# A change to a kernel

A Trainium2 kernel in Tile for eight cores. Each change is traced through the code before it is run; then its result is given, and at the end why.

## The inputs

From the reference program:

~~~python
D_MODEL = 1024
BATCH = 1
SEQ = 1024
DEPTH = 1
PLE_DIM = 256
D_RNN = 1280
RNN_BLOCKS = 10
RNN_BLOCK_W = D_RNN // RNN_BLOCKS
CONV_W = 4
LRU_C = 8.0
HEAD_DIM = 128
HEADS_PER_GROUP = 4
ATTN_PATTERNS = ((128, 1), (512, 4), (2048, 16))
N_GROUPS = len(ATTN_PATTERNS)
ATT_W = HEADS_PER_GROUP * HEAD_DIM
QKV_W = N_GROUPS * 3 * ATT_W
N_BRANCH = 2
N_IN = 2 * D_RNN + QKV_W + ATT_W + N_BRANCH * D_MODEL
ROPE_THETA = 10000.0
EPS = 1e-6
OFF_Z_RNN = D_RNN
OFF_QKV = 2 * D_RNN
OFF_Z_ATT = OFF_QKV + QKV_W
OFF_GATES = OFF_Z_ATT + ATT_W
kernel_name = "hybrid_rglru_dilated_attn_block"
_drawn_inputs = setup_float32
def setup_float32(seed: int = 0) -> dict:
    key = jax.random.key(0)
    ks = jax.random.split(key, 24)
    f32 = jnp.float32
    def nrm(k, shape, scale):
        return jax.random.normal(k, shape, f32) * scale
    u = jax.random.uniform(ks[9], (DEPTH, D_RNN), f32, minval=0.9, maxval=0.999)
    return {
        "x": nrm(ks[0], (BATCH, SEQ, D_MODEL), 1.0),
        "p": nrm(ks[1], (DEPTH, BATCH, SEQ, PLE_DIM), 1.0),
        "norm_mix": 1.0 + nrm(ks[2], (DEPTH, D_MODEL), 0.02),
        "w_in": nrm(ks[3], (DEPTH, D_MODEL, N_IN), D_MODEL ** -0.5),
        "b_in": nrm(ks[4], (DEPTH, N_IN), 0.01),
        "conv_w": nrm(ks[5], (DEPTH, CONV_W, D_RNN), CONV_W ** -0.5),
        "conv_b": nrm(ks[6], (DEPTH, D_RNN), 0.01),
        "w_rg_a": nrm(ks[7], (DEPTH, RNN_BLOCKS, RNN_BLOCK_W, RNN_BLOCK_W), RNN_BLOCK_W ** -0.5),
        "b_rg_a": nrm(ks[8], (DEPTH, D_RNN), 0.01),
        "w_rg_x": nrm(ks[10], (DEPTH, RNN_BLOCKS, RNN_BLOCK_W, RNN_BLOCK_W), RNN_BLOCK_W ** -0.5),
        "b_rg_x": nrm(ks[11], (DEPTH, D_RNN), 0.01),
        "lru_lambda": jnp.log(u) - jnp.log1p(-u),
        "q_norm": 1.0 + nrm(ks[12], (DEPTH, N_GROUPS, HEAD_DIM), 0.02),
        "k_norm": 1.0 + nrm(ks[13], (DEPTH, N_GROUPS, HEAD_DIM), 0.02),
        "w_o_rnn": nrm(ks[14], (DEPTH, D_RNN, D_MODEL), D_RNN ** -0.5),
        "w_o_att": nrm(ks[15], (DEPTH, ATT_W, D_MODEL), ATT_W ** -0.5),
        "w_out": nrm(ks[16], (DEPTH, D_MODEL, D_MODEL), D_MODEL ** -0.5),
        "norm_ple": 1.0 + nrm(ks[17], (DEPTH, D_MODEL), 0.02),
        "w_ple_gate": nrm(ks[18], (DEPTH, D_MODEL, D_MODEL), D_MODEL ** -0.5),
        "b_ple_gate": nrm(ks[19], (DEPTH, D_MODEL), 0.01),
        "w_ple": nrm(ks[20], (DEPTH, PLE_DIM, D_MODEL), PLE_DIM ** -0.5),
    }
def setup_float32(seed=0):
    import zlib
    import numpy as np
    out = dict(_drawn_inputs(seed))
    spreads = {}
    factors = {'norm_mix': 8.0,
     'b_in': 8.0,
     'conv_b': 24.238,
     'b_rg_a': 64.0,
     'b_rg_x': 64.0,
     'q_norm': 8.0,
     'k_norm': 8.0,
     'norm_ple': 64.0,
     'b_ple_gate': 64.0,
     'p': 3.089,
     'w_ple_gate': 4.625,
     'w_ple': 3.092}
    for name, (base, spread) in spreads.items():
        noise = np.random.default_rng([zlib.crc32(name.encode()), seed]).standard_normal(out[name].shape)
        drawn = base * np.exp(spread * noise) if base else spread * noise
        out[name] = __import__('jax').numpy.asarray(drawn.astype(out[name].dtype))
    for name, factor in factors.items():
        out[name] = (out[name] * factor).astype(out[name].dtype)
    return out
def setup_inputs():
    return {k: jnp.asarray(v).astype(jnp.bfloat16) for k, v in setup_float32(0).items()}
~~~

## The kernel

This version passes the check below. Parts that the changes do not touch are left out, as marked.

~~~python
import numpy as np
import ml_dtypes
from concourse import mybir, bass
from concourse.libnrt import CoreAddress, get_dma_mask_from_physical
from concourse.replica_groups import logical_to_physical_core_id
BF = mybir.dt.bfloat16
FH = mybir.dt.float16
F32 = mybir.dt.float32
ALU = mybir.AluOpType
ACTF = mybir.ActivationFunctionType
AX = mybir.AxisListType
GROUP = [list(range(8))]
OFF_QKV = 2560
OFF_ZA = OFF_QKV + 4608
OFF_G = OFF_ZA + 512
NEG = -1e30
SCALE = 128.0 ** -0.5
EPS = 1e-6
def input_shard_spec():
    return {"p": (None, None, ("core_a", "core_b", "hbm"), None)}
def _tables():
    bf = ml_dtypes.bfloat16
    pos = np.arange(1024, dtype=np.float64)
    inv = 10000.0 ** (-np.arange(0, 128, 2, dtype=np.float64) / 128)
    ang = pos[None, :] * inv[:, None]
    cs = np.zeros((2, 128, 2, 1024), np.float16)
    for s in range(2):
# ... lines 28 to 31 left out
    mk = np.zeros((2, 128, 2048), np.float32)
    i = np.arange(128)[:, None]
    for s in range(2):
        for rho in range(2):
            c = np.arange(384)[None, :]
            uq = 2 * i + rho
            uk = c - 128
            own = (uk <= uq) & (uk >= uq - 64)
            if s == 0:
                oth = (uk <= uq - 1) & (uk >= uq - 64)
            else:
                oth = (uk <= uq) & (uk >= uq - 63)
            mk[s, :, rho * 768:rho * 768 + 384] = np.where(own, 0, NEG)
            mk[s, :, rho * 768 + 384:rho * 768 + 768] = np.roll(np.where(oth, 0, NEG), -128, axis=1)
        j = np.arange(128)[None, :]
        mk[s, :, 1536:1664] = np.where(j >= i, 0, NEG)
        mk[s, :, 1664:1792] = np.where(j <= i, 0, NEG)
# ... lines 49 to 53 left out
    for c in range(8):
        h = c // 2
        A = [c, 8, 9, 10 + c, 18, 19]
# ... lines 57 to 69 left out
    cc = np.zeros((8, 128, 20), np.float32)
    for c in range(8):
        cc[c, :, 0] = 0.0 if c == 0 else 1.0
        cc[c, :, 1] = 0.5 if c == 0 else 0.0
        for e in range(8):
            cc[c, :, 2 + e] = 1.0 if e < c else 0.0
            cc[c, :, 10 + e] = 0.0 if e < c else 1.0
    idt = np.zeros((128, 3, 128), np.float32)
    idt[:, 0] = np.eye(128)
# ... lines 79 to 83 left out
def chip_of(arm):
    me = arm.logical % 8
    return me, [logical_to_physical_core_id(arm.logical - me + r, arm.node_id_4) for r in range(8)]
def kernel(tc, ins, outs):
    with tc.manual_schedule(engines={mybir.EngineType.Activation, mybir.EngineType.PE, mybir.EngineType.DVE}):
        _body(tc, ins, outs)
def _body(tc, ins, outs):
# ... lines 91 to 103 left out
    w_in = ins["w_in"][0].rearrange("(k p) n -> p k n", p=128)
    act, dve, pe, pool = nc.scalar, nc.vector, nc.tensor, nc.gpsimd
    def table(i):
        act.add_instruction(mybir.InstLoadActFuncSet(name=nc.get_next_instruction_name(), act_func_set_id=i, ins=[], outs=[]))
    EXP_TANH, LN_EXP = 0, 6
    with tc.tile_pool(name="main", bufs=1) as P, \
            tc.tile_pool(name="psum", bufs=6, space=bass.MemoryType.PSUM) as PS, \
            tc.tile_pool(name="psum2", bufs=2, space=bass.MemoryType.PSUM) as PS2:
        def wt(name, shape=(128, 1024), dt=BF):
            return P.tile(list(shape), dt, name=name, tag="w2k", bufs=25)
        def bank(dt=F32):
            return PS.tile([128, 512 if dt == F32 else 1024], dt, name="bank", tag="bank")
        idt = P.tile([128, 2, 128], FH, name="idt")
        act.dma_start(out=idt[:], in_=idt_d[:, 0:2, :])
        ident, perm = idt[:, 0], idt[:, 1]
        nm8 = P.tile([8, 128], BF, name="nm8")
        act.dma_start(out=nm8[:], in_=ins["norm_mix"][0].rearrange("(r c) -> r c", c=128))
        onesb = P.tile([128, 128], BF, name="onesb")
        pool.memset(onesb[:], 1.0)
        pA = P.tile([128, 128], BF, name="pA")
        pB = P.tile([128, 128], BF, name="pB")
        pool.memset(pA[:], 0.0)
        pool.memset(pB[:], 0.0)
        epsb = P.tile([128, 2], F32, name="epsb")
        pool.memset(epsb[:, 0:1], EPS)
        pool.memset(epsb[:, 1:2], 1e-18)
        pool.dma_start(out=pB[54:62, :], in_=ins["norm_ple"][0].rearrange("(r c) -> r c", c=128))
        sel = P.tile([128, 2, 64], BF, name="sel")
        table(LN_EXP)
        xs = []
        xr_d = x.rearrange("(u two) d -> two u d", two=2)
        def wcols(name, col, hold=None):
            t = wt(name)
            if hold is not None:
                hold.memset(t[:, 0:1], 0.0)
            nc.sync.dma_start(out=t[:].rearrange("p (k n) -> p k n", k=8), in_=w_in[:, :, bass.ds(col, 128)])
            return t[:].rearrange("p (k n) -> p k n", k=8)
        def wqkv(g, j, hold=None):
            return wcols(f"w_{g}_{j}", OFF_QKV + g * 1536 + j * 512 + hh * 128, hold)
        W = {}
        def load_x(t):
            xt = wt(f"x{t}")
            src = xr_d[bass.ds(s if t < 4 else so, 1), 128 * (t % 4):128 * (t % 4) + 128, :]
            nc.sync.dma_start(out=xt[:], in_=src.rearrange("o u d -> u (o d)"))
            xs.append(xt)
        for t in range(4):
            load_x(t)
# ... lines 151 to 156 left out
        for nm, o, n in (("conv_b", 0, 10), ("b_rg_a", 10, 10), ("b_rg_x", 20, 10), ("lru_lambda", 30, 10)):
            pool.dma_start(out=pB[o:o + n, :], in_=ins[nm][0].rearrange("(r c) -> r c", c=128))
        pool.dma_start(out=pB[40:43, :], in_=ins["q_norm"][0])
        pool.dma_start(out=pB[43:46, :], in_=ins["k_norm"][0])
        cc = P.tile([128, 20], F32, name="cc")
        act.dma_start(out=cc[:], in_=cc_d[bass.ds(pid, 1)].rearrange("o p a -> p (o a)"))
        cs = P.tile([128, 2, 1024], FH, name="cs")
        nc.sync.dma_start(out=cs[:], in_=cs_d[bass.ds(s, 1)].rearrange("o p a b -> p (o a) b"))
        def t1k(name, dt=FH):
            return P.tile([128, 512], dt, name=name, tag="t_" + name, bufs=2)
        def r4(name):
            return P.tile([128, 1024], F32, name=name, tag="r4", bufs=5)
        def r2(name):
            return P.tile([128, 1028], FH, name=name, tag="r2", bufs=7)
        nmx = P.tile([128, 8], F32, name="nmx")
        pc = P.tile([128, 64], F32, name="pc")
        ph = P.tile([128, 64], F32, name="ph")
        hnT = P.tile([128, 2, 8, 256], FH, name="hnT", tag="hnT")
        hnO = P.tile([128, 2, 8, 256], FH, name="hnO", tag="hnO")
        ssq = P.tile([128, 8], F32, name="ssq")
        rst = P.tile([128, 8], F32, name="rst")
        def square(t, eng):
            junk = P.tile([128, 2560], FH, name="junk", tag="S", bufs=2)
            if eng is act:
                act.activation(junk[:, 0:1024], xs[t][:], ACTF.Square, accum_out=ssq[:, t:t + 1])
            else:
                dve.scalar_tensor_tensor(out=junk[:, 0:1024], in0=xs[t][:], scalar=1.0, in1=xs[t][:],
                                         op0=ALU.mult, op1=ALU.mult, accum_out=ssq[:, t:t + 1])
        def rstd_pair(t0, n=2):
            act.activation(rst[:, t0:t0 + n], ssq[:, t0:t0 + n], ACTF.Ln, scale=1.0 / 1024, bias=epsb[:, 0:1])
            act.activation(rst[:, t0:t0 + n], rst[:, t0:t0 + n], ACTF.Exp, scale=-0.5)
        def evac_hn(k, src, o, n):
            dst = hnT[:, o // 256, k, :]
            if k % 2 == 0:
                dve.tensor_scalar(out=dst, in0=src, scalar1=nmx[:, k:k + 1], scalar2=None, op0=ALU.mult)
            else:
                act.activation(dst, src, ACTF.Copy, scale=nmx[:, k:k + 1])
        late = {}
        own = [hnT[:, :, k, :] for k in range(8)]
        oth = [hnO[:, :, k, :] for k in range(8)]
        def proj(w, rhs, n=512):
            ps = bank()
            for k in range(8):
                pe.matmul(ps[:, 0:n].rearrange("p (a b) -> p a b", a=2), lhsT=w[:, k, :], rhs=rhs[k], start=(k == 0), stop=(k == 7))
            return ps
        ident8 = P.tile([8, 8], BF, name="ident8")
        dve.tensor_copy(out=ident8[:], in_=ident[0:8, 0:8])
        warm = PS2.tile([128, 512], F32, name="po", tag="po")
        for i in range(72):
            if i == 64:
                ps = bank(BF)
                pe.transpose(ps[:, 0:8], nm8[:], ident8[:])
            pe.matmul(warm[:, 0:128], lhsT=onesb[:], rhs=onesb[:], start=True, stop=True)
        tbk = [bank() for j in range(6)] + [PS2.tile([128, 512], F32, name="po", tag="po") for j in range(2)]
        def pair_bank(k, t):
            o = 256 * (k % 2)
            return tbk[4 * (t // 2) + k // 2], o
        def diag(t):
            if t % 4 == 0:
                late["dg"] = t1k("tb")
            dgx = late["dg"][:, 128 * (t % 4):128 * (t % 4) + 128]
            dve.tensor_scalar(out=dgx, in0=ident, scalar1=rst[:, t:t + 1], scalar2=None, op0=ALU.mult)
            def mm(k, ps, o=128 * (t % 4)):
                pe.matmul(ps[:, o:o + 128], lhsT=xs[t][:, 128 * k:128 * k + 128], rhs=dgx, start=True, stop=True)
            late[t] = mm
        square(0, act)
        square(1, dve)
        rstd_pair(0)
        diag(0)
        diag(1)
        dve.tensor_copy(out=nmx[:], in_=ps[:, 0:8])
        square(2, act)
        square(3, dve)
        rstd_pair(2, 1)
        def tile_t(t):
            for k in range(8):
                ps, o = pair_bank(k, t)
                late[t](k, ps, o + 128 * (t % 2))
        def pair_evac(t0, ks):
            for k in ks:
                ps, o = pair_bank(k, t0)
                evac_hn(k, ps[:, o:o + 256], 128 * t0, 256)
        def xm_mm(ps, c0, ks):
            for k in ks:
                pe.matmul(ps[:, c0:c0 + 256], lhsT=w_xm[:, k, :], rhs=hnT[:, c0 // 256, k, :], start=(k == 0), stop=(k == 7))
        tile_t(0)
        tile_t(1)
        diag(2)
        tile_t(2)
        rstd_pair(3, 1)
        pair_evac(0, range(0, 2))
        diag(3)
        tile_t(3)
        pair_evac(0, range(2, 8))
        ps_xm = bank()
        xm_mm(ps_xm, 0, range(8))
        pair_evac(2, range(8))
        W[0, 2] = wqkv(0, 2, dve)
        rg = P.tile([128, 3, 2, 128], BF, name="rg")
        dve.memset(rg[:, 0:1, 0, 0:1], 0.0)
        dve.memset(rg[:, 1:2, 0, 0:1], 0.0)
        dve.memset(rg[:, 0:1, 1, 0:1], 0.0)
        dve.memset(rg[:, 1:2, 1, 0:1], 0.0)
        for j, nm in enumerate(("w_rg_a", "w_rg_x")):
            nc.sync.dma_start(out=rg[:, 0, j, :], in_=ins[nm][0][bass.ds(pid, 1)].rearrange("o i j -> i (o j)"))
            nc.sync.dma_start(out=rg[:, 1:3, j, :], in_=ins[nm][0][8:10].rearrange("o i j -> i o j"))
        W[1, 1] = wqkv(1, 1)
        w_xe = P.tile([128, 8, 256], BF, name="w_xe")
        dve.memset(w_xe[:, 0:1, 0:1], 0.0)
        nc.sync.dma_start(out=w_xe[:], in_=w_in[:, :, 1024:1280])
        vb = P.tile([128, 3, 128], BF, name="vb")
        dve.memset(vb[:, 0:1, 0:1], 0.0)
        b_in = ins["b_in"][0]
        bvs = b_in[OFF_QKV:OFF_QKV + 4608].rearrange("(o g j n) -> o g j n", o=1, g=3, j=3)[:, :, 2, bass.ds(hh * 128, 128)]
# ... lines 271 to 274 left out
        mk = P.tile([128, 2048], BF, name="mk")
        nc.sync.dma_start(out=mk[:], in_=mk_d[bass.ds(s, 1)].rearrange("o p a -> p (o a)"))
        w_zm = wcols("w_zm", 1280 + pid * 128)
        w_ze = P.tile([128, 8, 256], BF, name="w_ze")
        nc.sync.dma_start(out=w_ze[:], in_=w_in[:, :, 2304:2560])
        w_g = [wcols(f"w_g{j}", OFF_G + 1024 * j + pid * 128) for j in range(2)]
        pin = P.tile([128, 256], BF, name="pin")
        nc.sync.dma_start(out=pin[:], in_=ins["p"][0, 0])
        xm_mm(ps_xm, 256, range(8))
        identb = P.tile([128, 2, 128], BF, name="identb")
        dve.tensor_copy(out=identb[:, 0], in_=ident)
        def params():
            ps = bank()
            pe.matmul(ps[:, 0:64], lhsT=pA[:], rhs=sel[:, 0, :], start=True, stop=False)
            pe.matmul(ps[:, 0:64], lhsT=pB[:], rhs=sel[:, 1, :], start=False, stop=True)
            dve.tensor_copy(out=pc[:], in_=ps[:, 0:64])
            dve.tensor_scalar(out=ph[:], in0=pc[:], scalar1=0.5, scalar2=None, op0=ALU.mult)
            make_pg(0)
        xr = r2("xr")
        dve.memset(xr[:, 0:3], 0.0)
        def x_main(off, rhs):
            ps = ps_xm if off is s else proj(w_xm, rhs)
            if off is s:
                params()
            act.activation(xr[:, bass.ds(off + 3, 512, 2)], ps[:], ACTF.Identity, bias=pc[:, 0:1])
        Ko = P.tile([128, 512], FH, name="K0o")
        Kt = {0: P.tile([128, 512], FH, name="K0"), 1: P.tile([128, 512], FH, name="K1"), 2: P.tile([128, 512], FH, name="K2")}
        Qt = [P.tile([128, 512], FH, name=f"Q{g}") for g in range(3)]
        rqs = P.tile([128, 12], F32, name="rqs")
        pg = P.tile([128, 6, 128], FH, name="pg")
        def make_pg(g):
            for j in range(2):
                dve.tensor_scalar(out=pg[:, 3 * j + g], in0=perm, scalar1=pc[:, 42 + 3 * j + g:43 + 3 * j + g], scalar2=None, op0=ALU.mult)
        class QK:
            def __init__(self, g, j, half, sqe=None):
                self.g, self.j, self.half = g, j, half
                c = 3 * g + j
                ps = proj(W[g, j], own if half == 0 else oth)
                self.raw = raw = t1k("raw")
                self.sq = sq = t1k("sq", BF)
                self.ta = ta = t1k("ta")
                act.activation(raw[:], ps[:], ACTF.Identity, bias=pc[:, 6 + c:7 + c])
                cos = cs[:, 0, 512 * half:512 * half + 512]
                if sqe is act:
                    act.activation(sq[:], ps[:], ACTF.Square, bias=pc[:, 6 + c:7 + c])
                else:
                    pool.tensor_tensor(out=sq[:], in0=raw[:], in1=raw[:], op=ALU.mult)
                pool.tensor_tensor(out=ta[:], in0=raw[:], in1=cos, op=ALU.mult)
            def rot(self):
                g, j, half, raw, sq = self.g, self.j, self.half, self.raw, self.sq
                pr = self.pr = bank()
                pe.matmul(pr[:], lhsT=pg[:, 3 * j + g], rhs=raw[:], start=True, stop=True)
                pq = self.pq = bank()
                if j == 1:
                    pe.matmul(pq[:], lhsT=onesb[:], rhs=sq[:], start=True, stop=True)
                else:
                    for b in range(2):
                        for rho in range(2):
                            i = 2 * b + rho
                            pe.matmul(pq[:, i:i + 1], lhsT=sq[:, 256 * b + rho:256 * b + 256:2], rhs=onesb[:, 0:1], start=True, stop=True)
            def turn(self):
                g, j, half, ta = self.g, self.j, self.half, self.ta
                tb = t1k("tb")
                sin = cs[:, 1, 512 * half:512 * half + 512]
                dve.tensor_tensor(out=tb[:], in0=self.pr[:], in1=sin, op=ALU.mult)
                gain = pc[:, 42 + 3 * j + g:43 + 3 * j + g]
                dve.scalar_tensor_tensor(out=(ta if j == 1 else Qt[g])[:], in0=ta[:], scalar=gain, in1=tb[:], op0=ALU.mult, op1=ALU.add)
            def norm(self):
                g, half, pq = self.g, self.half, self.pq
                if self.j == 1:
                    lk = t1k("lk", F32)
                    self.rk = rk = t1k("rk")
                    act.activation(lk[:], pq[:], ACTF.Ln, scale=1.0 / 128, bias=epsb[:, 0:1])
                    act.activation(rk[:], lk[:], ACTF.Exp, scale=-0.5)
                else:
                    act.activation(rqs[:, 4 * g:4 * g + 4], pq[:, 0:4], ACTF.Ln, scale=1.0 / 128, bias=epsb[:, 0:1])
                    act.activation(rqs[:, 4 * g:4 * g + 4], rqs[:, 4 * g:4 * g + 4], ACTF.Exp, scale=-0.5)
            def key(self):
                dve.tensor_tensor(out=Kt[self.g][:, 512 * self.half:512 * self.half + 512], in0=self.ta[:], in1=self.rk[:], op=ALU.mult)
        V0 = [P.tile([128, 4, 128], FH, name=f"V0{o}") for o in range(2)]
        def v0():
            ps = bank()
            for t in range(4):
                for k in range(8):
                    pe.matmul(ps[:, 128 * t:128 * t + 128], lhsT=hnT[:, t // 2, k, 128 * (t % 2):128 * (t % 2) + 128], rhs=W[0, 2][:, k, :], start=(k == 0), stop=(k == 7))
            def evac():
              dve.tensor_tensor(out=V0[0][:], in0=ps[:].rearrange("p (t n) -> p t n", t=4),
                              in1=vb[:, 0:1].to_broadcast([128, 4, 128]), op=ALU.add)
            return evac
        V12 = P.tile([128, 2, 2, 2, 128], FH, name="V12")
        def v12(g):
            ps = bank()
            for nb in range(2):
                for rho in range(2):
                    i = 2 * nb + rho
                    for k in range(8):
                        pe.matmul(ps[:, 128 * i:128 * i + 128], lhsT=hnT[:, nb, k, rho:rho + 255:2], rhs=W[g, 2][:, k, :], start=(k == 0), stop=(k == 7))
            def evac():
              dve.tensor_tensor(out=V12[:, g - 1].rearrange("p a b n -> p (a b) n"), in0=ps[:].rearrange("p (t n) -> p t n", t=4),
                              in1=vb[:, g:g + 1].to_broadcast([128, 4, 128]), op=ALU.add)
            return evac
        def zhalf(ps, n, col, zb):
            act.activation(zb, ps[:, 0:n], ACTF.Identity, scale=0.5, bias=ph[:, col:col + 1])
        x_main(s, own)
        with tc.collective(replica_groups=GROUP, shared_outs=[hnO[:]], sems=1, stream="half") as ch:
# ... lines 380 to 388 left out
        hno = P.tile([128, 8, 132], FH, name="hno")
# ... lines 390 to 403 left out
        cb = r4("cb")
        act.activation(ca[:], xr[:, 0:1024], ACTF.Identity, scale=pc[:, 18:19], bias=pc[:, 30:31])
        q0.norm()
        dve.scalar_tensor_tensor(out=cb[:], in0=xr[:, 1:1025], scalar=pc[:, 19:20], in1=ca[:], op0=ALU.mult, op1=ALU.add)
# ... lines 408 to 414 left out
        xre = P.tile([128, 2, 132], FH, name="xre")
        for e in range(2):
            ps = proj(w_xe[:, :, 128 * e:128 * e + 128], [hno[:, k, :].rearrange('p (a b) -> p a b', a=2) for k in range(8)], 132)
            act.activation(xre[:, e, :], ps[:, 0:132], ACTF.Identity, bias=pc[:, 1 + e:2 + e])
        dve.tensor_scalar(out=xre[:, :, 0:4], in0=xre[:, :, 0:4], scalar1=cc[:, 0:1], scalar2=None, op0=ALU.mult)
        xce = P.tile([128, 2, 128], FH, name="xce")
        ce = P.tile([128, 10, 128], F32, name="ce", tag="S", bufs=2)[:, 0:4].rearrange("p (a e) t -> p a e t", a=2)
        w = lambda k, e: pc[:, 22 + 2 * k + e:23 + 2 * k + e]
        for e in range(2):
            act.activation(ce[:, 0, e], xre[:, e, 1:129], ACTF.Identity, scale=w(0, e), bias=pc[:, 31 + e:32 + e])
        for k in (1, 2, 3):
            for e in range(2):
                dve.scalar_tensor_tensor(out=xce[:, e] if k == 3 else ce[:, k % 2, e], in0=xre[:, e, 1 + k:129 + k], scalar=w(k, e),
                                         in1=ce[:, 1 - k % 2, e], op0=ALU.mult, op1=ALU.add)
        q1 = QK(1, 0, 0)
# ... lines 430 to 438 left out
        sp = P.tile([128, 4, 3], F32, name="sp")
        act.activation(sp[:, 0], lam, ACTF.Abs)
        act.activation(sp[:, 1], sp[:, 0], ACTF.Exp, scale=-1.0)
        act.activation(sp[:, 2], sp[:, 1], ACTF.Ln, bias=1.0)
        dve.tensor_scalar(out=sp[:, 3], in0=lam, scalar1=-1.0, scalar2=0.0, op0=ALU.mult, op1=ALU.max)
        lsc = P.tile([128, 3, 3], F32, name="lsc")
        dve.tensor_tensor(out=lsc[:, 1], in0=sp[:, 2], in1=sp[:, 3], op=ALU.add)
        dve.tensor_scalar(out=lsc[:, 0], in0=lsc[:, 1], scalar1=-4.0, scalar2=None, op0=ALU.mult)
        dve.tensor_scalar(out=lsc[:, 1], in0=lsc[:, 1], scalar1=4.0, scalar2=None, op0=ALU.mult)
        q1.norm()
        with tc.collective(replica_groups=GROUP, shared_outs=[Ko[:], V0[1][:]], sems=1, stream="pair") as c0:
            for arm in tc.SwitchCoreId([mybir.EngineType.Pool]):
# ... lines 451 to 455 left out
                c0.wait_inc(c0.sems[0], 2 * bin(get_dma_mask_from_physical(chip[me ^ 1], chip[me])).count("1"), acquire=[Ko[:], V0[1][:]])
        table(EXP_TANH)
        Tr = r4("Tr")
        Ti = r2("Ti")
        Tre = P.tile([128, 2, 128], F32, name="Tre")
        Tie = P.tile([128, 2, 128], FH, name="Tie")
        trs = P.tile([128, 2], F32, name="trs")
        rps = {}
        for n in range(2):
            for j in range(2):
                rps[n, j] = bank()
                pe.matmul(rps[n, j][:], lhsT=rg[:, 0, j, :], rhs=xc[:, 512 * n:512 * n + 512], start=True, stop=True)
            act.activation(Tr[:, 512 * n:512 * n + 512], rps[n, 0][:], ACTF.Tanh, scale=0.5, bias=ph[:, 33:34])
            act.activation(Ti[:, 512 * n:512 * n + 512], rps[n, 1][:], ACTF.Tanh, scale=0.5, bias=ph[:, 36:37])
        k2 = QK(2, 1, 0)
        for j in range(2):
# ... lines 472 to 474 left out
            for e in range(2):
                src = ps[:, 128 * e:128 * e + 128]
                bb = ph[:, 34 + 3 * j + e:35 + 3 * j + e]
                act.activation(Tre[:, e] if j == 0 else Tie[:, e], src, ACTF.Tanh, scale=0.5, bias=bb)
        v = r2("v")
        ve = P.tile([128, 2, 128], FH, name="ve")
# ... lines 481 to 486 left out
        a2 = r4("a2")
        act.activation(a[:], Tr[:], ACTF.Exp, scale=lsc[:, 0, 0:1], bias=lsc[:, 0, 0:1])
        act.activation(th[:], Tr[:], ACTF.Tanh, scale=lsc[:, 1, 0:1], bias=lsc[:, 1, 0:1])
        dve.scalar_tensor_tensor(out=ve[:], in0=Tie[:], scalar=1.0, in1=xce[:], op0=ALU.add, op1=ALU.mult)
        v12e = v12(2)
        v12e()
        the = P.tile([128, 2, 128], F32, name="the")
        ae = P.tile([128, 2, 128], F32, name="ae")
        a2e = P.tile([128, 2, 128], F32, name="a2e")
        car = P.tile([128, 4], F32, name="car")
        act.activation(ae[:], Tre[:], ACTF.Exp, scale=-1.0)
        act.activation(the[:], Tre[:], ACTF.Tanh)
        act.activation(car[:, 0:2], trs[:], ACTF.Exp, scale=-1.0)
        dve.tensor_tensor(out=a2e[:], in0=ae[:], in1=ae[:], op=ALU.mult)
        dve.scalar_tensor_tensor(out=a2e[:], in0=a2e[:], scalar=1.0, in1=the[:], op0=ALU.add, op1=ALU.mult)
        q2 = QK(2, 0, 0)
        pool.tensor_tensor(out=a2[:], in0=a[:], in1=a[:], op=ALU.mult)
        k2.rot()
        k2.turn()
        table(LN_EXP)
        zab, zaT = t1k("raw"), t1k("ta")
        ps_za = proj(w_za, own)
# ... lines 509 to 516 left out
        mue = P.tile([128, 2, 128], FH, name="mue")
        act.activation(a2e[:], a2e[:], ACTF.Ln, scale=0.25, bias=epsb[:, 1:2])
        act.activation(mue[:], a2e[:], ACTF.Exp, scale=0.5)
        dve.tensor_scalar(out=mue[:, :, 0:1], in0=mue[:, :, 0:1], scalar1=cc[:, 0:1], scalar2=cc[:, 1:2], op0=ALU.mult, op1=ALU.add)
        dve.tensor_tensor(out=ve[:], in0=ve[:], in1=mue[:], op=ALU.mult)
        he = P.tile([128, 2, 128], F32, name="he")
# ... lines 523 to 525 left out
        cg = P.tile([128, 8, 4], F32, name="cg")
# ... lines 527 to 530 left out
        zat = P.tile([128, 512], FH, name="zat")
        sa = P.tile([128, 8, 64], FH, name="sa")
        ra = P.tile([128, 8, 64], FH, name="ra")
        sav = sa[:].rearrange("p c i -> p (c i)")
        class Tile4:
            def __init__(self, b, rho):
                self.b, self.rho = b, rho
                self.n0 = n0 = 256 if b == 0 else 384
                self.base = base = 0 if b == 0 else 128
                mo = 128 if b == 0 else 0
                n12 = 128 * (b + 1)
                self.qc = qc = slice(256 * b + rho, 256 * b + 256, 2)
                self.S = S = P.tile([128, 1280], F32, name="S", tag="S", bufs=2)
                self.m4 = m4 = P.tile([128, 8], F32, name="m4", tag="m4", bufs=4)
# ... lines 545 to 547 left out
                def mm(ps, po, n, kap, g):
                    pe.matmul(ps[:, po:po + n], lhsT=Qt[g][:, qc], rhs=kap, start=True, stop=True)
                def mask(ps, n, g, m):
                    nonlocal col, idx
                    dve.tensor_tensor_reduce(out=S[:, col:col + n], in0=ps, in1=m, scale=rqs[:, 4 * g + qi:4 * g + qi + 1],
                                             scalar=-3e38, op0=ALU.add, op1=ALU.max, accum_out=m4[:, idx:idx + 1])
                    col += n
                    idx += 1
                ka = [t[:, base:base + n0] for t in (Kt[0], Ko)]
                if b == 0:
# ... lines 558 to 560 left out
                    mask(ps[:, 0:512], 512, 0, mk[:, 768 * rho + 128:768 * rho + 640])
                else:
                    pss = [bank(), bank()]
                    mm(pss[0], 0, 384, ka[0], 0)
# ... lines 565 to 571 left out
                for g in (1, 2):
                    mb = 1536 + 256 * (g - 1) + (128 if b == 0 else 0)
                    mask(ps[:, 256 * (g - 1):256 * (g - 1) + n12], n12, g, mk[:, mb:mb + n12])
                dve.tensor_reduce(out=m4[:, 4:5], in_=m4[:, 0:idx], axis=AX.X, op=ALU.max)
                dve.tensor_scalar(out=m4[:, 5:6], in0=m4[:, 4:5], scalar1=-SCALE, scalar2=None, op0=ALU.mult)
                self.col = col
            def exp(self):
                S, m4, col = self.S, self.m4, self.col
                self.Pt = Pt = P.tile([128, 1280], FH, name="Pt", tag="Pt", bufs=3)
                act.activation(Pt[:, 0:col], S[:, 0:col], ACTF.Exp, scale=SCALE, bias=m4[:, 5:6], accum_out=m4[:, 6:7])
            def diag(self):
                m4 = self.m4
                dve.reciprocal(out=m4[:, 7:8], in_=m4[:, 6:7])
                self.dg = dg = P.tile([128, 128], FH, name="dg", tag="dg", bufs=2)
                dve.tensor_scalar(out=dg[:], in0=ident, scalar1=m4[:, 7:8], scalar2=None, op0=ALU.mult)
            def pt(self):
                nch = self.col // 128
                b, rho, n0, base = self.b, self.rho, self.n0, self.base
                self.PT = PT = P.tile([128, 10, 128], FH, name="PT", tag="PT", bufs=4)
                for c0 in range(0, nch, 4):
                    c1_ = min(nch, c0 + 4)
                    ps = bank()
                    for c in range(c0, c1_):
                        pe.matmul(ps[:, 128 * (c - c0):128 * (c - c0) + 128], lhsT=self.Pt[:, 128 * c:128 * c + 128], rhs=self.dg[:], start=True, stop=True)
                    dst = PT[:, c0:c1_].rearrange("p c q -> p (c q)")
                    act.copy(out=dst, in_=ps[:, 0:128 * (c1_ - c0)])
            def pv(self):
# ... lines 599 to 601 left out
                for o in range(2):
                    for c in ((1, 2, 0) if (b, o) == (1, 1) else range(n0 // 128)):
                        vs.append(V0[o][:, base // 128 + c, :])
                for g in (1, 2):
# ... lines 606 to 608 left out
                po = PS2.tile([128, 512], F32, name="po", tag="po")
# ... lines 610 to 613 left out
        def z_main(off, rhs):
            ps = proj(w_zm, rhs)
            zhalf(ps, 512, 3, zb[:, bass.ds(off, 512, 2)])
        ze = P.tile([128, 2, 2, 128], FH, name="ze")
        snd = P.tile([128, 8, 3, 128], FH, name="snd")
        rcv = P.tile([128, 8, 3, 128], FH, name="rcv")
        def gate(j, off, rhs):
            ps = proj(w_g[j], rhs)
            dst = snd[:, :, 1 + j, bass.ds(off, 64, 2)]
            return lambda: act.activation(dst, ps[:].rearrange("p (c i) -> p c i", c=8), ACTF.Tanh, scale=0.5, bias=ph[:, 16 + j:17 + j])
        z_main(s, own)
        T0 = Tile4(0, 0)
        act.activation(a2[:], a2[:], ACTF.Ln, scale=0.25, bias=epsb[:, 1:2])
        act.activation(mu[:, 0:1024], a2[:], ACTF.Exp, scale=0.5)
        pool.memset(mu[:, 0:1], 0.5)
        pool.tensor_tensor(out=v[:, 0:1024], in0=v[:, 0:1024], in1=mu[:, 0:1024], op=ALU.mult)
        z_main(so, oth)
        T1 = Tile4(0, 1)
        table(EXP_TANH)
        act.activation(zT[:, 0:1024], zb[:, 0:1024], ACTF.Tanh)
        pool.tensor_tensor(out=zT[:, 0:1024], in0=zT[:, 0:1024], in1=zb[:, 0:1024], op=ALU.mult)
        pool.tensor_tensor(out=zb[:, 0:1024], in0=zT[:, 0:1024], in1=zb[:, 0:1024], op=ALU.add)
        for e in range(2):
            ps = proj(w_ze[:, :, 128 * e:128 * e + 128], [hno[:, k, 4:132].rearrange('p (a b) -> p a b', a=2) for k in range(8)], 128)
            dve.tensor_scalar(out=ze[:, 0, e], in0=ps[:, 0:128], scalar1=0.5, scalar2=ph[:, 4 + e:5 + e], op0=ALU.mult, op1=ALU.add)
        ps = bank(BF)
        for k in range(2):
            pe.transpose(ps[:, 128 * k:128 * k + 128], pin[:, 128 * k:128 * k + 128], identb[:, 0])
        pT = P.tile([128, 2, 128], BF, name="pT")
# ... lines 643 to 648 left out
        dve.tensor_tensor_scan(out=hm[:, 0:512], data0=a[:, 0:512], data1=v[:, 0:512], initial=0.0, op0=ALU.mult, op1=ALU.add)
        T0.diag()
        T1.diag()
        dve.tensor_tensor_scan(out=hm[:, 512:1024], data0=a[:, 512:1024], data1=v[:, 512:1024], initial=hm[:, 511:512], op0=ALU.mult, op1=ALU.add)
        g0b()
# ... lines 654 to 662 left out
        T3.exp()
        T2.diag()
        dve.scalar_tensor_tensor(out=zat[:], in0=zaT[:], scalar=1.0, in1=zab[:], op0=ALU.add, op1=ALU.mult)
        g1b = gate(1, so, oth)
        T2.pt()
        g1b()
        with tc.collective(replica_groups=GROUP, shared_outs=[rcv[:]], sems=3) as c2:
            inc = {}
            def send(n):
                inc[n] = c2.remote_dma_broadcast_einops(
                    rcv[:, :, n], snd[:, :, n],
                    remote_sem=c2.sems[n], rearrange="R p S f -> S p R f")
            send(1)
            pool.tensor_tensor(out=snd[:, :, 0], in0=hm[:, 0:1024].rearrange("p (c t) -> p c t", c=8),
                               in1=zb[:, 0:1024].rearrange("p (c t) -> p c t", c=8), op=ALU.mult)
            send(0)
# ... lines 679 to 681 left out
        cp = P.tile([128, 3, 2, 8], F32, name="cp")
        for e in range(2):
            dve.tensor_tensor(out=cp[:, 0, e], in0=cg[:, :, e], in1=cc[:, 2:10], op=ALU.mult)
            dve.tensor_tensor(out=cp[:, 1, e], in0=cg[:, :, 2 + e], in1=cc[:, 2:10], op=ALU.mult)
        for e in range(2):
            dve.tensor_tensor(out=cp[:, 0, e], in0=cp[:, 0, e], in1=cc[:, 10:18], op=ALU.add)
        for e in range(2):
            dve.tensor_tensor_scan(out=cp[:, 2, e], data0=cp[:, 0, e], data1=cp[:, 1, e], initial=0.0, op0=ALU.mult, op1=ALU.add)
        T3.diag()
        dve.scalar_tensor_tensor(out=ze[:, 0], in0=ze[:, 1], scalar=1.0, in1=ze[:, 0], op0=ALU.add, op1=ALU.mult)
        T0.pv()
        T1.pv()
        for e in range(2):
            dve.tensor_tensor_scan(out=he[:, e], data0=ae[:, e], data1=ve[:, e], initial=cp[:, 2, e, 7:8], op0=ALU.mult, op1=ALU.add)
        T3.pt()
        yx = P.tile([128, 2, 128], FH, name="yx")
        dve.tensor_tensor(out=yx[:], in0=he[:], in1=ze[:, 0], op=ALU.mult)
        T2.pv()
        T3.pv()
        with tc.collective(replica_groups=GROUP, shared_outs=[ra[:]], sems=1) as c3:
            inc = c3.remote_dma_broadcast_einops(ra[:], sa[:], remote_sem=c3.sems[0], rearrange="R p S f -> S p R f")
            c3.wait_inc(c3.sems[0], inc, acquire=[ra[:]])
        table(LN_EXP)
        def wrows(name, key, n):
            src = ins[key][0].rearrange("(k p) n -> p k n", p=128)
            r = []
            for k in range(n):
                t = wt(f"{name}{k}")
                nc.sync.dma_start(out=t[:], in_=src[:, k, :])
                r.append(t)
            return r
        w_or = wrows("w_or", "w_o_rnn", 10)
        w_pl = wrows("w_pl", "w_ple", 2)
        w_oa = wrows("w_oa", "w_o_att", 4)
        xres = wt("xres")
        nc.sync.dma_start(out=xres[:], in_=x[bass.ds(pid * 128, 128), :])
        w_ou = wrows("w_ou", "w_out", 8)
        w_pg = wrows("w_pg", "w_ple_gate", 8)
        bpg = P.tile([1, 1024], BF, name="bpg")
        nc.sync.dma_start(out=bpg[:], in_=ins["b_ple_gate"][0:1, :])
        peh = r2("peh")
        def p_half(n):
            ps = bank()
            for k in range(2):
                pe.matmul(ps[:], lhsT=pT[:, k, :], rhs=w_pl[k][:, 512 * n:512 * n + 512], start=(k == 0), stop=(k == 1))
            return ps
        yk = [rcv[:, r, 0] for r in range(8)] + [yx[:, e] for e in range(2)]
        mg = P.tile([128, 8, 128], BF, name="mg", tag="w2k", bufs=25)
        yrs = r4("yrs")
        def rnn_out(q):
            ps = bank()
            for d in range(4):
                dd = 4 * q + d
                for k in (8, 9, 0, 1, 2, 3, 4, 5, 6, 7):
                    pe.matmul(ps[:, 128 * d:128 * d + 128], lhsT=w_or[k][:, 128 * dd:128 * dd + 128], rhs=yk[k], start=(k == 8), stop=(k == 7))
            dve.scalar_tensor_tensor(
                out=yrs[:, 512 * q:512 * q + 512].rearrange("p (d t) -> p d t", d=4),
                in0=rcv[:, 4 * q:4 * q + 4, 1], scalar=1.0,
                in1=ps[:].rearrange("p (d t) -> p d t", d=4), op0=ALU.add, op1=ALU.mult)
        ops = [PS2.tile([128, 512], F32, name="po", tag="po") for n in range(2)]
# ... lines 742 to 750 left out
                out=tmp[:].rearrange("p (d t) -> p d t", d=4),
                in0=rcv[:, 4 * q:4 * q + 4, 2], scalar=1.0,
                in1=ps[:].rearrange("p (d t) -> p d t", d=4), op0=ALU.add, op1=ALU.mult)
            for d in (0, 2):
                dve.tensor_tensor(out=mg[:, 4 * q + d:4 * q + d + 2].rearrange("p d t -> p (d t)"), in0=tmp[:, 128 * d:128 * d + 256],
                                  in1=yrs[:, 512 * q + 128 * d:512 * q + 128 * d + 256], op=ALU.add)
        for q in range(2):
            rnn_out(q)
            att_out(q)
        x1p = r2("x1p")
        fs = P.tile([128, 8], F32, name="fs")
        junk2 = P.tile([128, 2560], FH, name="junk2", tag="S", bufs=2)
        xh = P.tile([128, 1024], FH, name="xh", tag="w2k", bufs=25)
        rnT = P.tile([128, 8, 128], FH, name="rnT", tag="w2k", bufs=25)
        def out_mm(n, ks):
            for k in ks:
                pe.matmul(ops[n][:], lhsT=mg[:, k, :], rhs=w_ou[k][:, 512 * n:512 * n + 512], start=(k == 0), stop=(k == 7))
        gps = [bank() for c in range(4)]
        rms = P.tile([128, 1], FH, name="rms")
        def rms_chain():
            dve.tensor_tensor(out=fs[:, 2:3], in0=fs[:, 0:1], in1=fs[:, 1:2], op=ALU.add)
            act.activation(fs[:, 3:4], fs[:, 2:3], ACTF.Ln, scale=1.0 / 1024, bias=epsb[:, 0:1])
            act.activation(fs[:, 4:5], fs[:, 3:4], ACTF.Exp, scale=0.5)
            act.activation(fs[:, 5:6], fs[:, 3:4], ACTF.Exp, scale=-0.5)
        def to_chan(n):
            dve.scalar_tensor_tensor(out=xh[:, 512 * n:512 * n + 512], in0=ops[n][:], scalar=0.5, in1=xres[:, 512 * n:512 * n + 512], op0=ALU.mult, op1=ALU.add)
            ps = bank(FH)
            for d in range(4):
                k = 4 * n + d
                pe.transpose(ps[:, 128 * d:128 * d + 128], xh[:, 128 * k:128 * k + 128], ident)
            act.activation(junk2[:, 512 * n:512 * n + 512], xh[:, 512 * n:512 * n + 512], ACTF.Square, accum_out=fs[:, n:n + 1])
            if n == 1:
                rms_chain()
            for d in range(4):
                k = 4 * n + d
                dve.tensor_scalar(out=rnT[:, k, :], in0=ps[:, 128 * d:128 * d + 128], scalar1=pc[:, 56 + k:57 + k], scalar2=1.0 / 64, op0=ALU.mult, op1=ALU.mult)
        def gate_mm(c, ks):
            for k in ks:
                pe.matmul(gps[c][:, 0:256], lhsT=rnT[:, k, :], rhs=w_pg[k][:, 256 * c:256 * c + 256], start=(k == 0), stop=False)
        def gate_bias(c):
            pe.matmul(gps[c][:, 0:256], lhsT=rrow[:], rhs=bpg[:, 256 * c:256 * c + 256], start=False, stop=True)
        def x1_sum(n):
            dve.tensor_tensor(out=x1p[:, 512 * n:512 * n + 512], in0=xh[:, 512 * n:512 * n + 512], in1=peh[:, 512 * n:512 * n + 512], op=ALU.add)
        out_mm(0, range(4))
        out_mm(1, range(2))
        out_mm(0, range(4, 8))
        out_mm(1, range(2, 6))
        to_chan(0)
        out_mm(1, range(6, 8))
        gate_mm(0, range(4))
        gate_mm(1, range(4))
        to_chan(1)
        dve.tensor_scalar(out=rms[:], in0=fs[:, 4:5], scalar1=1.0 / 64, scalar2=None, op0=ALU.mult)
        dve.tensor_scalar(out=fs[:, 6:7], in0=fs[:, 5:6], scalar1=32.0, scalar2=None, op0=ALU.mult)
        pps = [p_half(n) for n in range(2)]
        dve.tensor_scalar(out=peh[:, 0:512], in0=pps[0][:], scalar1=0.5, scalar2=None, op0=ALU.mult)
        table(EXP_TANH)
        gate_mm(0, range(4, 8))
        ps = bank()
        pe.matmul(ps[0:1, 0:128], lhsT=rms[:], rhs=ident, start=True, stop=True)
        rrow = P.tile([1, 128], FH, name="rrow")
        dve.tensor_copy(out=rrow[:], in_=ps[0:1, 0:128])
        x1_sum(0)
        gate_mm(1, range(4, 8))
        fin = P.tile([128, 4, 256], BF, name="fin", tag="w2k", bufs=25)
        every = [P.tile([128, 8, 512], BF, name=f"every{n}", tag=t) for n, t in enumerate(("hnT", "hnO"))]
        od = outs[0][0].rearrange("(c t) d -> t c d", t=128)
        def finish(c):
            q, o = 256 * (c % 2), 256 * c
            if c % 2 == 0:
                finish.T, finish.tp = t1k("raw"), t1k("ta")
            T, tp = finish.T[:, q:q + 256], finish.tp[:, q:q + 256]
            act.activation(T, gps[c][:, 0:256], ACTF.Tanh, scale=fs[:, 6:7])
            dve.tensor_tensor(out=tp, in0=T, in1=peh[:, o:o + 256], op=ALU.mult)
            dve.tensor_tensor(out=fin[:, c], in0=tp, in1=x1p[:, o:o + 256], op=ALU.add)
        gate_bias(0)
        finish(0)
        gate_bias(1)
        finish(1)
        act.mul(peh[:, 512:1024], pps[1][:], 0.5)
        x1_sum(1)
        for c in (2, 3):
            gate_mm(c, range(8))
            gate_bias(c)
            finish(c)
        pieces = [(0, 2, 0, 2), (2, 4, 0, 2), (4, 8, 0, 2), (0, 2, 2, 4), (2, 8, 2, 3), (2, 8, 3, 4)]
        with tc.collective(replica_groups=GROUP, shared_outs=[every[0][:], every[1][:]], sems=len(pieces)) as c4:
            def piece_of(core, c):
                return next(i for i, (a, z, c0, c1) in enumerate(pieces) if a <= core < z and c0 <= c < c1)
            for arm in tc.SwitchCoreId([mybir.EngineType.Pool]):
                me, chip = chip_of(arm)
                to = CoreAddress.from_physical(chip[0])
                masks = [get_dma_mask_from_physical(c, chip[0]) for c in chip]
                for c in range(4):
                    q = 256 * (c % 2)
                    c4.remote_dma(every[c // 2][:, me, q:q + 256], fin[:, c], remote_sem=c4.sems[piece_of(me, c)],
                                  pid=to.pnc, routing_id=to.rid, dma_engine_mask=masks[me])
                if me == 0:
                    for i, (a, z, c0, c1) in enumerate(pieces):
                        n, q = c0 // 2, 256 * (c0 % 2)
# ... lines 851 to 857 left out
~~~

## The check

Each version is built for the chip and then run in the instruction-level simulator with its race detector on. The run must end, and the outputs must be finite and agree with the reference within bounds. A version can fail by a data race, a semaphore race, a deadlock, NaN or inf, wrong values, a read of memory that it has not written, or a refusal by the build. The simulator fills memory that was never written with NaN and refuses most reads of bytes that still belong to an earlier tile. Tile gives a tile its slot at its first write; tiles of one tag take their slots in the order in which the code first writes them, while other ready work may be reordered; a deadlock over slots is found when the kernel is built. The race detector takes semaphore waits and drains, with what follows from them, as order. Queue order serves between TensorE's matmuls and transposes, except in the row-tile case below; on another engine it does not order a compute instruction's write after an earlier compute instruction's read, whatever the distance. It also counts as data races, when nothing orders them, two engines on one PSUM bank and 32-partition quadrant, reads included; two matmuls from different row tiles of one tiling mode into one bank and quadrant; and two Pool instructions in which different Q7 cores both read or both write the same 16 partitions, the cores being counted from each operand's start partition. A wait on an engine's compute instruction covers its earlier compute instructions. Most reads of SBUF or PSUM bytes last written under another tensor's name are refused, padding included.

## Change 1, to the kernel above

~~~diff
--- before.py
+++ after.py
@@ -182,12 +182,11 @@
             else:
                 dve.scalar_tensor_tensor(out=junk[:, 0:1024], in0=xs[t][:], scalar=1.0, in1=xs[t][:],
                                          op0=ALU.mult, op1=ALU.mult, accum_out=ssq[:, t:t + 1])
-        def rstd_pair(t0, n=2):
-            act.activation(rst[:, t0:t0 + n], ssq[:, t0:t0 + n], ACTF.Ln, scale=1.0 / 1024, bias=epsb[:, 0:1])
-            act.activation(rst[:, t0:t0 + n], rst[:, t0:t0 + n], ACTF.Exp, scale=-0.5)
+        def rstd(t0, n=1):
+            pool.tensor_scalar(out=rst[:, t0:t0 + n], in0=ssq[:, t0:t0 + n], scalar1=1024 * EPS, scalar2=-0.5, op0=ALU.add, op1=ALU.pow)
         def evac_hn(k, src, o, n):
             dst = hnT[:, o // 256, k, :]
-            if k % 2 == 0:
+            if k in ((2, 5, 7) if o == 0 else (0, 2, 4, 6)):
                 dve.tensor_scalar(out=dst, in0=src, scalar1=nmx[:, k:k + 1], scalar2=None, op0=ALU.mult)
             else:
                 act.activation(dst, src, ACTF.Copy, scale=nmx[:, k:k + 1])
@@ -202,8 +201,8 @@
         ident8 = P.tile([8, 8], BF, name="ident8")
         dve.tensor_copy(out=ident8[:], in_=ident[0:8, 0:8])
         warm = PS2.tile([128, 512], F32, name="po", tag="po")
-        for i in range(72):
-            if i == 64:
+        for i in range(65):
+            if i == 56:
                 ps = bank(BF)
                 pe.transpose(ps[:, 0:8], nm8[:], ident8[:])
             pe.matmul(warm[:, 0:128], lhsT=onesb[:], rhs=onesb[:], start=True, stop=True)
@@ -221,13 +220,12 @@
             late[t] = mm
         square(0, act)
         square(1, dve)
-        rstd_pair(0)
+        rstd(0, 2)
         diag(0)
         diag(1)
-        dve.tensor_copy(out=nmx[:], in_=ps[:, 0:8])
+        dve.tensor_scalar(out=nmx[:], in0=ps[:, 0:8], scalar1=32.0, scalar2=None, op0=ALU.mult)
         square(2, act)
         square(3, dve)
-        rstd_pair(2, 1)
         def tile_t(t):
             for k in range(8):
                 ps, o = pair_bank(k, t)
@@ -241,13 +239,12 @@
                 pe.matmul(ps[:, c0:c0 + 256], lhsT=w_xm[:, k, :], rhs=hnT[:, c0 // 256, k, :], start=(k == 0), stop=(k == 7))
         tile_t(0)
         tile_t(1)
+        rstd(2, 2)
         diag(2)
+        diag(3)
         tile_t(2)
-        rstd_pair(3, 1)
-        pair_evac(0, range(0, 2))
-        diag(3)
         tile_t(3)
-        pair_evac(0, range(2, 8))
+        pair_evac(0, range(8))
         ps_xm = bank()
         xm_mm(ps_xm, 0, range(8))
         pair_evac(2, range(8))
@@ -701,7 +698,6 @@
         with tc.collective(replica_groups=GROUP, shared_outs=[ra[:]], sems=1) as c3:
             inc = c3.remote_dma_broadcast_einops(ra[:], sa[:], remote_sem=c3.sems[0], rearrange="R p S f -> S p R f")
             c3.wait_inc(c3.sems[0], inc, acquire=[ra[:]])
-        table(LN_EXP)
         def wrows(name, key, n):
             src = ins[key][0].rearrange("(k p) n -> p k n", p=128)
             r = []
@@ -768,19 +764,17 @@
         gps = [bank() for c in range(4)]
         rms = P.tile([128, 1], FH, name="rms")
         def rms_chain():
-            dve.tensor_tensor(out=fs[:, 2:3], in0=fs[:, 0:1], in1=fs[:, 1:2], op=ALU.add)
-            act.activation(fs[:, 3:4], fs[:, 2:3], ACTF.Ln, scale=1.0 / 1024, bias=epsb[:, 0:1])
-            act.activation(fs[:, 4:5], fs[:, 3:4], ACTF.Exp, scale=0.5)
-            act.activation(fs[:, 5:6], fs[:, 3:4], ACTF.Exp, scale=-0.5)
+            pool.tensor_scalar(out=fs[:, 2:3], in0=fs[:, 0:1], scalar1=fs[:, 1:2], scalar2=1024 * EPS, op0=ALU.add, op1=ALU.add)
+            pool.tensor_scalar(out=rms[:], in0=fs[:, 2:3], scalar1=2.0 ** -22, scalar2=0.5, op0=ALU.mult, op1=ALU.pow)
+            pool.tensor_scalar(out=fs[:, 6:7], in0=fs[:, 2:3], scalar1=2.0 ** -20, scalar2=-0.5, op0=ALU.mult, op1=ALU.pow)
+        def xh_half(n):
+            dve.scalar_tensor_tensor(out=xh[:, 512 * n:512 * n + 512], in0=ops[n][:], scalar=0.5, in1=xres[:, 512 * n:512 * n + 512], op0=ALU.mult, op1=ALU.add)
         def to_chan(n):
-            dve.scalar_tensor_tensor(out=xh[:, 512 * n:512 * n + 512], in0=ops[n][:], scalar=0.5, in1=xres[:, 512 * n:512 * n + 512], op0=ALU.mult, op1=ALU.add)
             ps = bank(FH)
             for d in range(4):
                 k = 4 * n + d
                 pe.transpose(ps[:, 128 * d:128 * d + 128], xh[:, 128 * k:128 * k + 128], ident)
             act.activation(junk2[:, 512 * n:512 * n + 512], xh[:, 512 * n:512 * n + 512], ACTF.Square, accum_out=fs[:, n:n + 1])
-            if n == 1:
-                rms_chain()
             for d in range(4):
                 k = 4 * n + d
                 dve.tensor_scalar(out=rnT[:, k, :], in0=ps[:, 128 * d:128 * d + 128], scalar1=pc[:, 56 + k:57 + k], scalar2=1.0 / 64, op0=ALU.mult, op1=ALU.mult)
@@ -795,16 +789,16 @@
         out_mm(1, range(2))
         out_mm(0, range(4, 8))
         out_mm(1, range(2, 6))
+        xh_half(0)
         to_chan(0)
         out_mm(1, range(6, 8))
+        pps = [p_half(0)]
         gate_mm(0, range(4))
+        xh_half(1)
+        dve.tensor_scalar(out=peh[:, 0:512], in0=pps[0][:], scalar1=0.5, scalar2=None, op0=ALU.mult)
+        to_chan(1)
         gate_mm(1, range(4))
-        to_chan(1)
-        dve.tensor_scalar(out=rms[:], in0=fs[:, 4:5], scalar1=1.0 / 64, scalar2=None, op0=ALU.mult)
-        dve.tensor_scalar(out=fs[:, 6:7], in0=fs[:, 5:6], scalar1=32.0, scalar2=None, op0=ALU.mult)
-        pps = [p_half(n) for n in range(2)]
-        dve.tensor_scalar(out=peh[:, 0:512], in0=pps[0][:], scalar1=0.5, scalar2=None, op0=ALU.mult)
-        table(EXP_TANH)
+        rms_chain()
         gate_mm(0, range(4, 8))
         ps = bank()
         pe.matmul(ps[0:1, 0:128], lhsT=rms[:], rhs=ident, start=True, stop=True)
@@ -827,7 +821,7 @@
         finish(0)
         gate_bias(1)
         finish(1)
-        act.mul(peh[:, 512:1024], pps[1][:], 0.5)
+        act.mul(peh[:, 512:1024], p_half(1)[:], 0.5)
         x1_sum(1)
         for c in (2, 3):
             gate_mm(c, range(8))
~~~

### Trace

1. Hunks in order.
 (a) `rstd_pair` (ACT Ln, Exp) becomes `rstd`, one Pool `tensor_scalar` from `ssq` into `rst`; `evac_hn` gets a new split of k between DVE and ACT.
 (b) The warm loop runs 65 trips instead of 72, with the transpose into `ps` at i == 56.
 (c) `rstd(2, 2)` and `diag(3)` now stand before `tile_t(2)`; `nmx` is scaled by 32.
 (d) All of `pair_evac(0, ...)` follows `tile_t(3)`.
 (e) `table(LN_EXP)` after c3 is removed.
 (f) `rms_chain` becomes three Pool ops over `fs` and `rms`; `xh_half` is split out of `to_chan`.
 (g) The tail is reordered: `p_half(0)` is earlier, `gate_mm(1, range(4))` later, and `table(EXP_TANH)` goes.
 (h) `p_half(1)` is called inside `act.mul`.

2. Algebra of `rstd`. The old value was (ssq/1024 + EPS)^-0.5. The new one is (ssq + 1024*EPS)^-0.5, which is the old one divided by 32. `nmx[:]` is now `ps[:, 0:8]` times 32.0, and `evac_hn` multiplies by `nmx`, so `hnT` keeps its value. Could fp16 `dgx` lose bits? With x near unit variance, `rst` is about 1/32 = 0.031, a normal fp16 number with a full mantissa. A power of two scales exactly. `nmx` is F32 and about 256, which is harmless.

3. Who writes `rst` and `ssq` before the reads? `square(0, act)` and `square(1, dve)` write columns 0 and 1, then `rstd(0, 2)` reads 0:2. `square(2, act)` and `square(3, dve)` write columns 2 and 3, and `rstd(2, 2)` reads 2:4. `diag(t)` reads column t on DVE after that. Columns 4 to 7 are unused in the printed lines. `EPS` is a module constant.

4. Is the Pool instruction legal? Both operands are SBUF F32 tiles, so the ban on GpSimd touching PSUM, which the Trainium skill states, is not met. The pointer scalar `fs[:, 1:2]` is `[128, 1]` F32 from SBUF. The Trainium skill does not say which ALU ops GpSimd takes, so `ALU.pow` remains a small uncertainty rather than a fault shown. For the Pool-core race, every operand starts at partition 0, so core k handles partitions 16k to 16k+15 in each instruction. Reading `fs[:, 2:3]` just after Pool wrote it therefore stays on one core, and Tile tracks the dependence.

5. Can Pool's place in the path close a cycle? DVE order is `square(1)`, `diag(0)`, `diag(1)`, the `nmx` scaling, `square(3)`, `diag(2)`, `diag(3)`. `diag(0)` waits for Pool, which waits for ACT square 0 and DVE square 1, both earlier. `square(3)` needs the `S` slot of an earlier `junk`, freed when its square ends. `diag(2)` needs Pool on squares 2 and 3, again earlier. Pool itself is not in the manual set, so ready work there may move ahead.

6. PSUM slots at the front. Tag `bank` has 6: `ps` first, then tbk[0..3] in `tile_t(0)`, tbk[4] and tbk[5] in `tile_t(2)`. That is seven tiles, so tbk[5] needs a release. `ps` is last read by the `nmx` scaling, ahead of `diag(2)` on DVE, so PE's `tile_t(2)` finds it free in time. tbk[6] and tbk[7] use `po`: `warm` holds one of the two slots, and its last access is the warm loop. `ps_xm` is the eighth `bank` tile and needs tbk[0], read by k = 0 and 1 of `pair_evac(0, range(8))`. Those need only tiles 0 and 1, whose matmuls PE has already issued. Delaying the evacuations past `tile_t(3)` therefore blocks nothing: `tile_t(2)` and `tile_t(3)` never wait for an evacuation.

7. Evacuation split. For o == 0, k = 2, 5, 7 go to DVE; 0, 1, 3, 4, 6 to ACT. tbk[1] holds k = 2 (DVE) and 3 (ACT), tbk[2] holds 4 (ACT) and 5 (DVE), tbk[3] holds 6 (ACT) and 7 (DVE). Two engines in one bank would be a conflict if unordered. Each pair lies in a single tile, and Tile orders accesses by different engines to the same bank within a tensor. The o == 256 arm, 0, 2, 4, 6 on DVE, is the former split. Every k is written once per half.

8. Warm loop. i = 0 to 64 includes i == 56, so `ps` exists and holds the transposed `nm8`. The later warm matmuls write another tile. Nothing reads `warm`.

9. Activation tables. The front stays on `table(LN_EXP)`; its remaining early ACT ops are Square and Copy. In the tail, `table(EXP_TANH)` before the `zT` Tanh now persists to the end unless an unseen line loads another. ACT ops afterwards in print: Square, Tanh and `act.mul`. Ln has gone with `rms_chain`. Is Square served by set 0? The Trainium skill says cheap functions are filler in every set, with Square in the tightest accuracy class. att_out is partly left out, so its ACT functions, if any, are not seen.

10. Algebra of `rms_chain`. Let T = fs0 + fs1 + 1024*EPS. Old `rms` = sqrt(T/1024)/64 = sqrt(T)/2048; new (T*2^-22)^0.5 = sqrt(T)/2048. Old fs6 = 32*32/sqrt(T); new (T*2^-20)^-0.5 = 1024/sqrt(T). Both agree. Columns 3, 4 and 5 have no remaining printed reader. `rms` is fp16 as before.

11. Tail order. PE: transposes of half 0, `out_mm(1, 6..7)`, `p_half(0)`, `gate_mm(0, 0..3)`, transposes of half 1, `gate_mm(1, 0..3)`, `gate_mm(0, 4..7)`, the `rms` matmul. DVE: `xh_half(0)`, `rnT` 0..3, `xh_half(1)`, `peh` low half, `rnT` 4..7, `rrow`. `gate_mm(0)` needs `rnT` 0..3, from transposes issued before it. The half 1 transposes need `xh_half(1)`, which needs `out_mm(1)`, already issued. `rrow` needs Pool's `rms`, which needs the two ACT Squares of `xh`. All edges point backward in the code. `rms_chain` is called after `to_chan(1)`, so `fs[:, 1:2]` is written.

12. Tail `bank` slots in first-write order: transpose 0, pps[0], gps[0], transpose 1, gps[1], the `rms` bank make six. `p_half(1)` reuses transpose 0, freed by `rnT` 0..3; gps[2] and gps[3] find pps[0] and transpose 1 free. Each gps tile owns a bank, so the open groups of gps[0] and gps[1] cannot clear each other's written-bits.

13. `peh[:, 0:512]` is written before `x1_sum(0)` and `finish(0)`; `peh[:, 512:1024]` by `act.mul` before `x1_sum(1)`. `p_half(1)[:]` evaluates before `act.mul` is emitted, so the matmuls precede the read. No printed use of `pps[1]`, `rstd_pair` or `fs[:, 5:6]` remains.

14. Weighing: scales balance, slots suffice and no wait closes a loop. The riskiest new access is Pool's read of `fs[:, 1:2]` and write of `rms`, closed by `rms_chain()` standing after `to_chan(1)` and before the matmul on `rms[:]`. The remaining doubts are `pow` on Pool and unseen ACT functions. The forecast is a pass.

Verdict before the run: it passes the check (chance of passing: 87 in 100).

### Result

The version was refused by the build.

~~~text
AssertionError: tensor_scalar on nc.gpsimd: op0=add and op1=pow must each be one of bypass, add, subtract, mult, max, min, is_equal, is_gt, is_ge, is_le, is_lt, the Pool engine's TENSOR_SCALAR op set (neuron-cc: NCC_IXCG966 "Instruction engine check failed (Pool)"; a bit-vector op pair is a Vector-engine-only form there, NCC_IBIR766). not_equal and the bit-vector ops run on nc.vector.tensor_scalar; divide, pow, mod and abs_max on neither engine's tensor_scalar
~~~

## Why change 1 failed

Another version passed the same check. Against the failing version:

~~~diff
--- before.py
+++ after.py
@@ -127,6 +127,9 @@
         epsb = P.tile([128, 2], F32, name="epsb")
         pool.memset(epsb[:, 0:1], EPS)
         pool.memset(epsb[:, 1:2], 1e-18)
+        halves = P.tile([128, 3], F32, name="halves")
+        pool.memset(halves[:, 0:2], -0.5)
+        pool.memset(halves[:, 2:3], 0.5)
         pool.dma_start(out=pB[54:62, :], in_=ins["norm_ple"][0].rearrange("(r c) -> r c", c=128))
         sel = P.tile([128, 2, 64], BF, name="sel")
         table(LN_EXP)
@@ -183,7 +186,8 @@
                 dve.scalar_tensor_tensor(out=junk[:, 0:1024], in0=xs[t][:], scalar=1.0, in1=xs[t][:],
                                          op0=ALU.mult, op1=ALU.mult, accum_out=ssq[:, t:t + 1])
         def rstd(t0, n=1):
-            pool.tensor_scalar(out=rst[:, t0:t0 + n], in0=ssq[:, t0:t0 + n], scalar1=1024 * EPS, scalar2=-0.5, op0=ALU.add, op1=ALU.pow)
+            pool.tensor_scalar(out=rst[:, t0:t0 + n], in0=ssq[:, t0:t0 + n], scalar1=1024 * EPS, scalar2=None, op0=ALU.add)
+            pool.tensor_tensor(out=rst[:, t0:t0 + n], in0=rst[:, t0:t0 + n], in1=halves[:, 0:n], op=ALU.pow)
         def evac_hn(k, src, o, n):
             dst = hnT[:, o // 256, k, :]
             if k in ((2, 5, 7) if o == 0 else (0, 2, 4, 6)):
@@ -765,8 +769,10 @@
         rms = P.tile([128, 1], FH, name="rms")
         def rms_chain():
             pool.tensor_scalar(out=fs[:, 2:3], in0=fs[:, 0:1], scalar1=fs[:, 1:2], scalar2=1024 * EPS, op0=ALU.add, op1=ALU.add)
-            pool.tensor_scalar(out=rms[:], in0=fs[:, 2:3], scalar1=2.0 ** -22, scalar2=0.5, op0=ALU.mult, op1=ALU.pow)
-            pool.tensor_scalar(out=fs[:, 6:7], in0=fs[:, 2:3], scalar1=2.0 ** -20, scalar2=-0.5, op0=ALU.mult, op1=ALU.pow)
+            pool.tensor_scalar(out=fs[:, 3:4], in0=fs[:, 2:3], scalar1=2.0 ** -22, scalar2=None, op0=ALU.mult)
+            pool.tensor_tensor(out=rms[:], in0=fs[:, 3:4], in1=halves[:, 2:3], op=ALU.pow)
+            pool.tensor_scalar(out=fs[:, 5:6], in0=fs[:, 2:3], scalar1=2.0 ** -20, scalar2=None, op0=ALU.mult)
+            pool.tensor_tensor(out=fs[:, 6:7], in0=fs[:, 5:6], in1=halves[:, 0:1], op=ALU.pow)
         def xh_half(n):
             dve.scalar_tensor_tensor(out=xh[:, 512 * n:512 * n + 512], in0=ops[n][:], scalar=0.5, in1=xres[:, 512 * n:512 * n + 512], op0=ALU.mult, op1=ALU.add)
         def to_chan(n):
~~~

The build stops at a Pool `tensor_scalar` whose pair is `op0=ALU.add, op1=ALU.pow`. Only `rstd` carries that pair: `pool.tensor_scalar(out=rst[:, t0:t0 + n], ..., scalar1=1024 * EPS, scalar2=-0.5, op0=ALU.add, op1=ALU.pow)`. Its first call, `rstd(0, 2)`, meets the assertion while the kernel is being traced, so the later code is never reached. The rule comes from the message: both ops of a Pool `tensor_scalar` must be in a list of bypass, add, subtract, mult, max, min and comparisons. `pow` is not in it, and the message adds that Vector's `tensor_scalar` does not take it either.

Two lines of `rms_chain`, with `op0=ALU.mult, op1=ALU.pow`, break the same rule and would be refused next; not run, since the build stopped earlier.

The repair keeps the add or mult as a one-op `tensor_scalar` and moves the power to `pool.tensor_tensor(..., op=ALU.pow)` against `halves`, filled with -0.5 in columns 0 and 1 and 0.5 in column 2. The illegal form is gone from all three places, so this is a cure; the arithmetic is unchanged.

On a chip. The build refuses this version, so no program exists and nothing reaches a chip.

The trace in hindsight. Step 4 went wrong. It asked whether the Pool instruction is legal, checked memory, pointer scalar and cores, then left `ALU.pow` as "a small uncertainty rather than a fault shown". That let an open question stand for permission on the one new operation. The printed code held a warning: the passing kernel's printed Pool arithmetic is `tensor_tensor` with `ALU.mult` or `ALU.add`, its `tensor_scalar` calls are all on `dve`, and its powers -0.5 and 0.5 go through ACT Ln and Exp. That is a hint only; the op list itself comes from the message.

Step 14 named `pow` as a doubt but ranked the read of `fs[:, 1:2]` as the riskiest access. The scale arithmetic in steps 2 and 10 holds. Step 9's list of ACT ops after `table(EXP_TANH)` leaves out the Exp of `T3.exp()` and the copies of `pt`; they followed that table before the change too, so its result stands. Step 4's "SBUF F32 tiles" leaves out `rms`, which is fp16, as step 10 says.

To carry over. When a change moves arithmetic onto another engine, check each ALU op against what that engine accepts for that instruction form: Pool's `tensor_scalar` takes no `pow`, while the passing version issues it through Pool's `tensor_tensor`.
